# A change to a kernel

A Trainium2 kernel in Tile. Each change is traced through the code before it is run; then its result is given, and at the end why.

## The reference

~~~python
import jax, jax.numpy as jnp
from jax import lax
import numpy as np
D_MODEL = 1024
BATCH = 1
SEQ = 256
DEPTH = 2
CHUNK = 64
N_META = 16
CONV_WIDTH = 31
POOL_WINDOWS = (2, 4, 8, 16)
N_POOL_GROUPS = len(POOL_WINDOWS)
POOL_GROUP = D_MODEL // N_POOL_GROUPS
D_FF = 2816
N_EXPERTS = 8
TOP_K = 2
D_FF_EXPERT = 3584
N_MIX_A = (DEPTH + 1) // 2
N_MIX_B = DEPTH // 2
N_DENSE = (DEPTH + 1) // 2
N_MOE = DEPTH // 2
RMS_EPS = 1e-6
LN_EPS = 1e-5
kernel_name = "hybrid_conv_pool_moe_encoder"
def rms_norm(x, g):
    xf = x.astype(jnp.float32)
    y = xf * lax.rsqrt(jnp.mean(xf * xf, axis=-1, keepdims=True) + RMS_EPS)
    return y.astype(x.dtype) * g
def layer_norm(x, g, b):
    xf = x.astype(jnp.float32)
    mu = jnp.mean(xf, axis=-1, keepdims=True)
    var = jnp.mean(jnp.square(xf - mu), axis=-1, keepdims=True)
    y = (xf - mu) * lax.rsqrt(var + LN_EPS)
    return y.astype(x.dtype) * g + b
def conformer_conv(h, w_pw1, b_pw1, w_dw, b_dw, ln_g, ln_b, w_pw2, b_pw2):
    u = h @ w_pw1 + b_pw1
    a, gate = jnp.split(u, 2, axis=-1)
    u = a * jax.nn.sigmoid(gate)
    u = lax.conv_general_dilated(
        u, w_dw[:, None, :].astype(u.dtype),
        window_strides=(1,), padding=((CONV_WIDTH - 1, 0),),
        dimension_numbers=("NWC", "WIO", "NWC"),
        feature_group_count=D_MODEL) + b_dw
    u = jax.nn.silu(layer_norm(u, ln_g, ln_b))
    return u @ w_pw2 + b_pw2
def multiscale_pool(h, w_group, scale):
    B, L, _ = h.shape
    hg = h.reshape(B, L, N_POOL_GROUPS, POOL_GROUP).astype(jnp.float32)
    pos = jnp.arange(L)
    outs = []
    for gi, w in enumerate(POOL_WINDOWS):
        xg = hg[:, :, gi, :]
        cs = jnp.cumsum(xg, axis=1)
        cs_shift = jnp.pad(cs, ((0, 0), (w, 0), (0, 0)))[:, :L]
        count = jnp.minimum(pos + 1, w).astype(jnp.float32)[None, :, None]
        outs.append((cs - cs_shift) / count - xg)
    pooled = jnp.stack(outs, axis=2).astype(h.dtype)
    mixed = jnp.einsum("blgc,gcd->blgd", pooled, w_group)
    return mixed.reshape(B, L, D_MODEL) * scale
def swiglu(h, w_gate, w_up, w_down):
    return (jax.nn.silu(h @ w_gate) * (h @ w_up)) @ w_down
def moe_swiglu(h, w_router, e_gate, e_up, e_down):
    logits = (h @ w_router).astype(jnp.float32)
    top_vals, top_idx = lax.top_k(logits, TOP_K)
    top_w = jax.nn.softmax(top_vals, axis=-1)
    combine = jnp.sum(jax.nn.one_hot(top_idx, N_EXPERTS, dtype=jnp.float32)
                      * top_w[..., None], axis=-2).astype(h.dtype)
    y = jnp.zeros_like(h)
    for e in range(N_EXPERTS):
        y = y + combine[..., e:e + 1] * swiglu(h, e_gate[e], e_up[e], e_down[e])
    return y
def setup_inputs(seed: int = 0) -> dict:
    key = jax.random.key(seed)
    ks = iter(jax.random.split(key, 32))
    D = D_MODEL
    def nrm(shape, fan_in):
        return jax.random.normal(next(ks), shape, jnp.float32) * (fan_in ** -0.5)
    def gain(shape):
        return 1.0 + 0.05 * jax.random.normal(next(ks), shape, jnp.float32)
    def bias(shape):
        return 0.02 * jax.random.normal(next(ks), shape, jnp.float32)
    return {
        "x": jax.random.normal(next(ks), (BATCH, SEQ, D), jnp.float32),
        "meta_tokens": jax.random.normal(next(ks), (N_META, D), jnp.float32),
        "conv_w_pw1": nrm((N_MIX_A, D, 2 * D), D),
        "conv_b_pw1": bias((N_MIX_A, 2 * D)),
        "conv_w_dw": nrm((N_MIX_A, CONV_WIDTH, D), CONV_WIDTH),
        "conv_b_dw": bias((N_MIX_A, D)),
        "conv_ln_g": gain((N_MIX_A, D)),
        "conv_ln_b": bias((N_MIX_A, D)),
        "conv_w_pw2": nrm((N_MIX_A, D, D), D),
        "conv_b_pw2": bias((N_MIX_A, D)),
        "pool_w_group": nrm((N_MIX_B, N_POOL_GROUPS, POOL_GROUP, POOL_GROUP), POOL_GROUP),
        "pool_scale": gain((N_MIX_B, D)),
        "ffn_w_gate": nrm((N_DENSE, D, D_FF), D),
        "ffn_w_up": nrm((N_DENSE, D, D_FF), D),
        "ffn_w_down": nrm((N_DENSE, D_FF, D), D_FF),
        "moe_w_router": nrm((N_MOE, D, N_EXPERTS), D),
        "moe_w_gate": nrm((N_MOE, N_EXPERTS, D, D_FF_EXPERT), D),
        "moe_w_up": nrm((N_MOE, N_EXPERTS, D, D_FF_EXPERT), D),
        "moe_w_down": nrm((N_MOE, N_EXPERTS, D_FF_EXPERT, D), D_FF_EXPERT),
        "mix_norm_g": gain((DEPTH, D)),
        "ffn_norm_g": gain((DEPTH, D)),
        "final_norm_g": gain((D,)),
    }
def reference(x, meta_tokens,
              conv_w_pw1, conv_b_pw1, conv_w_dw, conv_b_dw, conv_ln_g, conv_ln_b,
              conv_w_pw2, conv_b_pw2,
              pool_w_group, pool_scale,
              ffn_w_gate, ffn_w_up, ffn_w_down,
              moe_w_router, moe_w_gate, moe_w_up, moe_w_down,
              mix_norm_g, ffn_norm_g, final_norm_g):
    B = x.shape[0]
    meta = jnp.broadcast_to(meta_tokens[None].astype(x.dtype), (B, N_META, D_MODEL))
    h = jnp.concatenate([meta, x], axis=1)
    for i in range(DEPTH):
        j = i // 2
        hn = rms_norm(h, mix_norm_g[i])
        if i % 2 == 0:
            h = h + conformer_conv(hn, conv_w_pw1[j], conv_b_pw1[j], conv_w_dw[j],
                                   conv_b_dw[j], conv_ln_g[j], conv_ln_b[j],
                                   conv_w_pw2[j], conv_b_pw2[j])
        else:
            h = h + multiscale_pool(hn, pool_w_group[j], pool_scale[j])
        hn = rms_norm(h, ffn_norm_g[i])
        if i % 2 == 0:
            h = h + swiglu(hn, ffn_w_gate[j], ffn_w_up[j], ffn_w_down[j])
        else:
            h = h + moe_swiglu(hn, moe_w_router[j], moe_w_gate[j], moe_w_up[j], moe_w_down[j])
    h = h[:, N_META:]
    return rms_norm(h, final_norm_g)
_drawn_inputs = setup_inputs
def setup_inputs(seed=0):
    import zlib
    import numpy as np
    out = dict(_drawn_inputs(seed))
    spreads = {}
    factors = {'conv_ln_b': 3.159}
    for name, (base, spread) in spreads.items():
        noise = np.random.default_rng([zlib.crc32(name.encode()), seed]).standard_normal(out[name].shape)
        drawn = base * np.exp(spread * noise) if base else spread * noise
        out[name] = __import__('jax').numpy.asarray(drawn.astype(out[name].dtype))
    for name, factor in factors.items():
        out[name] = (out[name] * factor).astype(out[name].dtype)
    return out
~~~

## The kernel

This version passes the check below. Parts that the changes do not touch are left out, as marked.

~~~python
import numpy as np
import concourse.bass as bass
import concourse.tile as tile
from concourse import mybir
F32 = mybir.dt.float32
F32R = mybir.dt.float32r
I32 = mybir.dt.int32
U32 = mybir.dt.uint32
AF = mybir.ActivationFunctionType
OP = mybir.AluOpType
PSUM = bass.MemoryType.PSUM
D = 1024
SEQ = 256
META = 16
T = SEQ + META
KC = D // 128
TAPS = 31
DFF = 2816
FC = DFF // 128
FH = FC // 2
NE = 8
DFE = 3584
FT = DFE // 512
WINDOWS = (2, 4, 8, 16)
RMS_EPS = 1e-6
LN_EPS = 1e-5
RAW, RAW_BUFS = 2048, 9
UNIT, W_BUFS = 1024, 6
PE_TAPS = ((4, 11), (5, TAPS), (6, TAPS), (7, TAPS))
DG = 8
POOL_AFTER = (2, 4, 6, 7)
COLS = {}
_o = 0
for _n, _w in (("b_pw1", 16), ("w_dw", KC * TAPS), ("b_dw", KC), ("ln_g", KC), ("ln_b", KC),
               ("b_pw2", KC), ("mix_g0", KC), ("mix_g1", KC), ("ffn_g0", KC), ("ffn_g1", KC),
               ("pool_scale", KC), ("w_router", KC * NE)):
    COLS[_n] = slice(_o, _o + _w)
    _o += _w
NSMALL = _o
class Weights:
    def __init__(self, nc, raw_pool, hi_pool, lo_pool, tiles):
        self.nc, self.raw_pool, self.hi_pool, self.lo_pool = nc, raw_pool, hi_pool, lo_pool
        self.tiles, self.units = tiles, []
        for i, (_, sizes) in enumerate(tiles):
            s = 0
            for n in sizes:
                self.units.append((i, s, n))
                s += n
        self.raw, self.done = {}, {}
        self.loaded = self.n_hi = self.n_lo = self.used = self.freed = 0
    def load(self, parts=False):
        if self.loaded == len(self.tiles):
            return
        src, sizes = self.tiles[self.loaded]
        t = self.raw_pool.tile([128, RAW], F32, name="raw")
        s = 0
        for n in sizes if parts else [sum(sizes)]:
            self.nc.sync.dma_start(t[:, s:s + n], src[:, s:s + n])
            s += n
        self.raw[self.loaded] = t
        self.loaded += 1
    def hi(self, upto=None):
        end = min(self.freed + W_BUFS, len(self.units))
        while self.n_hi < (end if upto is None else min(end, upto)):
            i, s, n = self.units[self.n_hi]
            hi = self.hi_pool.tile([128, UNIT], F32R, name="w_hi")
            lo = self.lo_pool.tile([128, UNIT], F32R, name="w_lo")
            self.nc.scalar.copy(hi[:, :n], self.raw[i][:, s:s + n])
            self.done[self.n_hi] = (hi[:, :n], lo[:, :n])
            self.n_hi += 1
    def lo(self):
        while self.n_lo < self.n_hi:
            i, s, n = self.units[self.n_lo]
            hi, lo = self.done[self.n_lo]
            self.nc.vector.tensor_sub(lo, self.raw[i][:, s:s + n], hi.bitcast(F32))
            self.n_lo += 1
            if self.n_lo == len(self.units) or self.units[self.n_lo][0] != i:
                del self.raw[i]
                self.load()
    def next(self):
        self.used += 1
        assert self.used <= self.n_lo
        return self.done.pop(self.used - 1)
    def release(self, n=1):
        self.freed += n
        self.hi()
def body(tc, xT, w_pw1, w_pw2, w_gu, w_dn, w_pool, m_gate, m_up, m_down, small, final_g, out):
    from contextlib import ExitStack
    nc = tc.nc
    PE, ACT, DVE, POOL = nc.tensor, nc.scalar, nc.vector, nc.gpsimd
    ctx = ExitStack()
    def pool(stack, name, bufs=1, **kw):
        return stack.enter_context(tc.tile_pool(name=name, bufs=bufs, reuse_waits="tile", **kw))
    ctx.enter_context(tc.manual_schedule())
    consts = pool(ctx, "consts")
    raw_pool = pool(ctx, "raw", RAW_BUFS)
    hi_pool = pool(ctx, "whi", W_BUFS)
    lo_pool = pool(ctx, "wlo", W_BUFS)
    sm = consts.tile([128, NSMALL], F32)
    nc.scalar.dma_start(sm, small)
    def col(name, i):
        return sm[:, COLS[name]][:, i:i + 1]
    hs = ctx.enter_context(ExitStack())
    hp = pool(hs, "hp", side="right")
    dense = ctx.enter_context(ExitStack())
    act = pool(dense, "act", side="right")
    tmp = pool(dense, "tmp", 2, side="right")
    h = hp.tile([128, KC, T], F32, name="h")
    for k in range(0, KC, 2):
        nc.sync.dma_start(h[:, k:k + 2], xT[:, k:k + 2])
    tiles = []
    for j in range(KC):
        tiles.append((w_pw1[j], [1024, 1024]))
    for j in range(KC // 2):
        tiles.append((w_pw2[j], [1024, 1024]))
    for s in range(2):
        for f in range(FH):
            tiles.append((w_gu[s * FH + f], [1024, 1024]))
        for m in range(KC):
            tiles.append((w_dn[s, m], [768, 640]))
            if s == 1 and m in POOL_AFTER:
                tiles.append((w_pool[POOL_AFTER.index(m)], [512]))
    steps = [(e, f) for e in range(NE) for f in range(FT)]
    def moe_tile(w, i):
        e, f = steps[i]
        for p in range(2):
            tiles.append((w[e, f, p], [1024, 1024]))
    for i in range(len(steps)):
        moe_tile(m_gate, i)
        moe_tile(m_up, i)
        if i:
            moe_tile(m_down, i - 1)
    moe_tile(m_down, len(steps) - 1)
    W = Weights(nc, raw_pool, hi_pool, lo_pool, tiles)
    for i in range(RAW_BUFS):
        W.load(parts=i < 2)
    diff = consts.tile([128, SEQ], F32)
    POOL.iota(diff, pattern=[[1, SEQ]], base=0, channel_multiplier=-1,
              allow_small_or_imprecise_dtypes=True)
    diff_m = consts.tile([META, META], F32)
    POOL.iota(diff_m, pattern=[[1, META]], base=META, channel_multiplier=-1,
              allow_small_or_imprecise_dtypes=True)
    slots = consts.tile([128, 128], F32)
    POOL.iota(slots, pattern=[[1, 128]], base=0, channel_multiplier=0,
              allow_small_or_imprecise_dtypes=True)
    mean = consts.tile([128, 128], F32)
    DVE.memset(mean, 1.0 / D)
    avg = consts.tile([128, 128], F32)
    DVE.memset(avg, 1.0 / 128)
    neg_avg = consts.tile([128, 128], F32)
    DVE.memset(neg_avg, -1.0 / 128)
    ones = consts.tile([128, 128], F32)
    DVE.memset(ones, 1.0)
    eps = consts.tile([128, 2], F32)
    DVE.memset(eps[:, 0:1], RMS_EPS)
    DVE.memset(eps[:, 1:2], LN_EPS)
    ident = consts.tile([128, 128], F32)
    DVE.tensor_scalar(ident, diff[:, :128], 0.0, None, op0=OP.is_equal)
    before = consts.tile([128, 128], F32)
    DVE.tensor_scalar(before, diff[:, :128], 0.0, None, op0=OP.is_gt)
    wr = consts.tile([128, KC, NE], F32)
    spare = consts.tile([128, 1], F32)
    def table(func):
        ACT.activation(spare, eps[:, 0:1], func)
    def rsqrt(dst, ms, e, scratch, n, p=128):
        ev = RMS_EPS if e == 0 else LN_EPS
        s = scratch.tile([p, n], F32, name="rs_s", bufs=1)
        ACT.activation(s, ms, AF.Sqrt, bias=eps[:p, e:e + 1])
        r0 = scratch.tile([p, n], F32, name="rs_r", bufs=1)
        DVE.reciprocal(r0, s)
        t1 = scratch.tile([p, n], F32, name="rs_t", bufs=1)
        DVE.scalar_tensor_tensor(t1, r0, -0.5, r0, op0=OP.mult, op1=OP.mult)
        DVE.scalar_tensor_tensor(t1, ms, ev, t1, op0=OP.add, op1=OP.mult)
        DVE.scalar_tensor_tensor(dst, t1, 1.5, r0, op0=OP.add, op1=OP.mult)
    def mm3(ps, w, x, first, last):
        PE.matmul(ps, lhsT=w[0], rhs=x[0], start=first, stop=False)
        PE.matmul(ps, lhsT=w[0], rhs=x[1], start=False, stop=False)
        PE.matmul(ps, lhsT=w[1], rhs=x[0], start=False, stop=last)
    xh = act.tile([128, KC, T], F32R, name="xh")
    xl = act.tile([128, KC, T], F32R, name="xl")
    rstd = act.tile([128, T], F32, name="rstd")
    def split(hi, lo, src):
        ACT.copy(hi, src)
        DVE.tensor_sub(lo, src, hi.bitcast(F32))
    def scaled_hi(k, src, g):
        ACT.activation(xh[:, k], src, AF.Copy, scale=g)
    def scaled_lo(k, src, g):
        DVE.scalar_tensor_tensor(xl[:, k], src, g, xh[:, k].bitcast(F32), op0=OP.mult,
                                 op1=OP.subtract)
    def blocks(w, n):
        return [t.rearrange("p (k m) -> p k m", k=n) for t in w]
    def column(psum, behind):
        ps = psum.tile([128, T], F32, name="mm")
        wh, wl = blocks(W.next(), KC)
        for k in range(KC):
            mm3(ps, (wh[:, k], wl[:, k]), (xh[:, k], xl[:, k]), k == 0, k == KC - 1)
        W.release()
        behind(ps)
        W.lo()
    def square(src, **kw):
        sq = tmp.tile([128, T], F32, name="sq", bufs=4)
        ACT.activation(sq, src, AF.Square, **kw)
        return sq
    def add_mean(ps, n, x):
        PE.matmul(ps, lhsT=mean, rhs=x, start=(n == 0), stop=(n == KC - 1))
    with ExitStack() as cs:
        cv = pool(cs, "cv", side="right")
        dg_pool = pool(cs, "dg", 4, side="right")
        psum = pool(cs, "cps", 5, space=PSUM)
        pstat = pool(cs, "cst", 1, space=PSUM)
        u = cv.tile([128, KC, TAPS - 1 + T], F32, name="u")
        v = cv.tile([128, KC, T], F32, name="v")
        POOL.memset(u[:, :, :TAPS - 1], 0.0)
        for k in range(KC):
            scaled_hi(k, h[:, k], col("mix_g0", k))
            scaled_lo(k, h[:, k], col("mix_g0", k))
        W.hi(1)
        W.lo()
        ms = pstat.tile([128, T], F32, name="ms")
        active, done, tap_i = [], [], [0]
        def taps(n):
            for _ in range(n):
                if not active:
                    return
                tap_i[0] += 1
                i = tap_i[0] % min(len(active), 3)
                c, j = active[i]
                w = col("w_dw", c * TAPS + j)
                if j == 0:
                    DVE.tensor_scalar(v[:, c], u[:, c, 0:T], w, col("b_dw", c), op0=OP.mult,
                                      op1=OP.add)
                else:
                    DVE.scalar_tensor_tensor(v[:, c], u[:, c, j:j + T], w, v[:, c], op0=OP.mult,
                                             op1=OP.add)
                if j == TAPS - 1:
                    done.append(c)
                    active.pop(i)
                else:
                    active[i] = (c, j + 1)
        pe_taps = [(c, j) for c, n in PE_TAPS for j in range(n)]
        pe_taps = [pe_taps[i:i + DG] for i in range(0, len(pe_taps), DG)]
        diags = []
        def build_diags():
            if not pe_taps:
                return
            group = pe_taps.pop(0)
            t = dg_pool.tile([128, DG, 128], F32, name="dg")
            for i, (c, j) in enumerate(group):
                ACT.activation(t[:, i], ident, AF.Copy, scale=col("w_dw", c * TAPS + j))
            diags.append((group, t))
        sig = {}
        def glu_gate(c, ps):
            if c == 0:
                W.hi(2)
                W.lo()
                for k in range(KC):
                    add_mean(ms, k, square(h[:, k]))
                rsqrt(rstd, ms, 0, tmp, T)
                W.hi()
                W.lo()
            a = tmp.tile([128, T], F32, name="hn")
            DVE.tensor_mul(a, ps, rstd)
            sig[c] = tmp.tile([128, T], F32, name="sig")
            ACT.activation(sig[c], a, AF.Sigmoid, bias=col("b_pw1", KC + c))
        def glu(c, ps):
            b = tmp.tile([128, T], F32, name="hn")
            DVE.tensor_mul(b, ps, rstd)
            DVE.scalar_tensor_tensor(u[:, c, TAPS - 1:], b, col("b_pw1", c), sig.pop(c), op0=OP.add,
                                     op1=OP.mult)
        on_pe = dict(PE_TAPS)
        for c in range(KC):
            column(psum, lambda ps: glu_gate(c, ps))
            taps(2)
            column(psum, lambda ps: glu(c, ps))
            if c not in on_pe:
                active.append((c, 0))
            taps(3)
            if c >= 4:
                build_diags()
        mu = pstat.tile([128, T], F32, name="mu")
        msq = pstat.tile([128, T], F32, name="ms")
        z0 = cv.tile([128, T], F32, name="z0")
        z = lambda c: z0 if c == 0 else v[:, c]
        cm, n_sum, shifted = [], [0], []
        def shift():
            while cm and done:
                c = done.pop(0)
                DVE.tensor_sub(z(c), v[:, c], cm[0])
                shifted.append((c, square(z(c))))
        def sums():
            while shifted:
                c, sq = shifted.pop(0)
                add_mean(msq, n_sum[0], sq)
                add_mean(mu, n_sum[0], z(c))
                n_sum[0] += 1
        pc = {}
        while diags:
            group, t = diags.pop(0)
            for i, (c, j) in enumerate(group):
                if j == 0:
                    pc[c] = psum.tile([128, T], F32, name="mm")
                whole = on_pe[c] == TAPS
                end = j == on_pe[c] - 1
                PE.matmul(pc[c], lhsT=t[:, i], rhs=u[:, c, j:j + T], start=(j == 0),
                          stop=end and not whole)
                if end:
                    b = col("b_dw", c)
                    if whole:
                        PE.matmul(pc[c], lhsT=neg_avg, rhs=v[:, 0], start=False, stop=True)
                        shifted.append((c, square(pc[c], bias=b)))
                    ACT.activation(v[:, c], pc[c], AF.Identity, bias=b)
                    if not whole:
                        active.append((c, on_pe[c]))
                    elif not cm:
                        cm.append(pstat.tile([128, T], F32, name="cm"))
                        PE.matmul(cm[0], lhsT=avg, rhs=v[:, 0], start=True, stop=True)
            build_diags()
            taps(DG)
            shift()
            if len(shifted) > 1:
                sums()
        taps(KC * TAPS)
        shift()
        table(AF.Sqrt)
        sums()
        d2 = tmp.tile([128, T], F32, name="hn")
        ACT.activation(d2, mu, AF.Square)
        var = tmp.tile([128, T], F32, name="sig")
        DVE.tensor_sub(var, msq, d2)
        rsqrt(rstd, var, 1, tmp, T)
        table(AF.Silu)
        dr = cv.tile([128, T], F32, name="dr")
        DVE.tensor_mul(dr, mu, rstd)
        for k in range(KC):
            n = tmp.tile([128, T], F32, name="hn")
            DVE.tensor_mul(n, z(k), rstd)
            DVE.tensor_sub(n, n, dr)
            s = tmp.tile([128, T], F32, name="sig")
            ACT.activation(s, n, AF.Silu, scale=col("ln_g", k), bias=col("ln_b", k))
            split(xh[:, k], xl[:, k], s)
        def mixed(m, ps):
            DVE.scalar_tensor_tensor(h[:, m], ps, col("b_pw2", m), h[:, m], op0=OP.add, op1=OP.add)
        ws = [blocks(W.next(), KC) for _ in range(4)]
        ps4 = [psum.tile([128, T], F32, name="mm") for _ in range(4)]
        for k in range(KC):
            for m in range(4):
                wh, wl = ws[m]
                mm3(ps4[m], (wh[:, k], wl[:, k]), (xh[:, k], xl[:, k]), k == 0, k == KC - 1)
        W.release(4)
        for m in range(4):
            mixed(m, ps4[m])
        W.lo()
        for m in range(4, KC):
            column(psum, lambda ps: mixed(m, ps))
    h3 = h[:, :, META:]
    toks = ((0, META, 128), (1, META + 128, 128), (2, 0, META))
    po = pool(dense, "po", side="right")
    y_t = po.tile([128, 2, D], F32, name="y_t")
    y_m = po.tile([META, D], F32, name="y_m")
    band = po.tile([128, 4, SEQ], F32R, name="band")
    band_m = po.tile([META, 4, META], F32R, name="band_m")
    def make_band(dst, diff, n, scratch):
        c0 = scratch.tile([n[0], n[1]], F32, name="b0", bufs=1)
        eq = scratch.tile([n[0], n[1]], F32, name="b1", bufs=1)
        DVE.tensor_scalar(eq, diff, 0.0, None, op0=OP.is_equal)
        for i, w in enumerate(WINDOWS):
            DVE.tensor_scalar(c0, diff, 0.0, 1.0 / w, op0=OP.is_ge, op1=OP.mult)
            DVE.scalar_tensor_tensor(c0, diff, float(w), c0, op0=OP.is_lt, op1=OP.mult)
            DVE.tensor_sub(dst[:, i], c0, eq)
    with ExitStack() as cs:
        ff = pool(cs, "ff", side="right")
        psum = pool(cs, "fps", 3, space=PSUM)
        pstat = pool(cs, "fst", 1, space=PSUM)
        ppool = pool(cs, "fpt", 2, space=PSUM)
        gh = ff.tile([128, FH, T], F32R, name="gh")
        gl = ff.tile([128, FH, T], F32R, name="gl")
        ms = pstat.tile([128, T], F32, name="ms")
        for k in range(KC):
            scaled_hi(k, h[:, k], col("ffn_g0", k))
            scaled_lo(k, h[:, k], col("ffn_g0", k))
        sl = {}
        def gate(s, f, ps):
            if s == 0 and f == 0:
                for k in range(KC):
                    add_mean(ms, k, square(h[:, k]))
                rsqrt(rstd, ms, 0, tmp, T)
            a = tmp.tile([128, T], F32, name="hn")
            DVE.tensor_mul(a, ps, rstd)
            sl[f] = tmp.tile([128, T], F32, name="sig")
            ACT.activation(sl[f], a, AF.Silu)
        def up(f, ps):
            b = tmp.tile([128, T], F32, name="hn")
            DVE.tensor_mul(b, ps, rstd)
            DVE.tensor_mul(b, b, sl.pop(f))
            split(gh[:, f], gl[:, f], b)
        st = pstat.tile([128, 3], F32, name="st")
        sqs = {}
        def pool_sums(m):
            for b, t0, n in toks:
                PE.matmul(st[:n, b:b + 1], lhsT=sqs[m][:, t0:t0 + n], rhs=mean[:, 0:1],
                          start=(m == 0 and b == 0), stop=(m == KC - 1 and b == 2),
                          skip_group_check=True)
        def pool_products(g):
            wh, wl = blocks(W.next(), 2)
            pt = ppool.tile([128, 2, 256], F32, name="pt")
            pm = ppool.tile([META, 256], F32, name="pm", bufs=1)
            for b, t0, n in toks:
                ps = pm if b == 2 else pt[:, b]
                for c in range(2):
                    k = 2 * g + c
                    x = (xh[:, k, t0:t0 + n], xl[:, k, t0:t0 + n])
                    mm3(ps, x, (wh[:, c], wl[:, c]), c == 0, c == 1)
            W.release()
            d = slice(g * 256, g * 256 + 256)
            ACT.copy(y_t[:, :, d], pt)
            ACT.copy(y_m[:, d], pm)
            W.lo()
        for s in range(2):
            for f in range(FH):
                column(psum, lambda ps: gate(s, f, ps))
                column(psum, lambda ps: up(f, ps))
            if s == 0:
                make_band(band, diff, (128, SEQ), ff)
                make_band(band_m, diff_m, (META, META), ff)
                for k in range(KC):
                    DVE.tensor_scalar(wr[:, k], sm[:, COLS["w_router"]][:, k * NE:(k + 1) * NE],
                                      col("ffn_g1", k), None, op0=OP.mult)
            else:
                table(AF.Sqrt)
            for m in range(KC):
                ps = psum.tile([128, T], F32, name="mm")
                for k0, n in ((0, 6), (6, 5)):
                    wh, wl = blocks(W.next(), n)
                    for k in range(n):
                        mm3(ps, (wh[:, k], wl[:, k]), (gh[:, k0 + k], gl[:, k0 + k]),
                            k0 + k == 0, k0 + k == FH - 1)
                    W.release()
                    if k0 == 0:
                        W.lo()
                DVE.tensor_add(h[:, m], ps, h[:, m])
                if s == 1:
                    g = col("mix_g1", m)
                    scaled_hi(m, h[:, m], g)
                    scaled_lo(m, h[:, m], g)
                    sqs[m] = square(h[:, m])
                W.lo()
                if s == 1:
                    if m:
                        pool_sums(m - 1)
                    if m in POOL_AFTER and m < KC - 1:
                        pool_products(POOL_AFTER.index(m))
        pool_sums(KC - 1)
        pool_products(3)
        rst = po.tile([128, 3], F32, name="rst")
# ... lines 455 to 457 left out
    xth = res.tile([128, 2, D], F32R, name="xth")
    xtl = res.tile([128, 2, D], F32R, name="xtl")
    rc = res.tile([128, 2, NE, 2], F32, name="rc")
    posm = res.tile([128, 2, NE], F32, name="posm")
    cnt_i = res.tile([128, 1], I32, name="cnt_i")
    rt = pool(ctx, "rt")
    with ExitStack() as cs:
        yp = pool(cs, "yp", side="right")
        psum = pool(cs, "pps", 2, space=PSUM)
        ptr = pool(cs, "ptr", 4, space=PSUM)
        pacc = pool(cs, "pacc", 1, space=PSUM)
        yh, yl = (t.rearrange("p k t -> p (k t)")[:, :2 * D].rearrange("p (b d) -> p b d", b=2)
                  for t in (xh, xl))
        ymh = yp.tile([META, D], F32R, name="ymh")
        yml = yp.tile([META, D], F32R, name="yml")
        lgT = pacc.tile([NE, SEQ], F32, name="lgT")
        sst = pacc.tile([128, 2], F32, name="sst")
        tr = {}
        def weigh(d):
            d = slice(d * 512, d * 512 + 512)
            for hi, lo, src, r in ((yh[:, 0, d], yl[:, 0, d], y_t[:, 0, d], rst[:, 0:1]),
                                   (yh[:, 1, d], yl[:, 1, d], y_t[:, 1, d], rst[:, 1:2]),
                                   (ymh[:, d], yml[:, d], y_m[:, d], rst[:META, 2:3])):
                ACT.activation(hi, src, AF.Copy, scale=r)
                DVE.scalar_tensor_tensor(lo, src, r, hi.bitcast(F32), op0=OP.mult, op1=OP.subtract)
        def window(m):
            d = slice(m * 128, m * 128 + 128)
            g = m // 2
            ps = psum.tile([128, SEQ], F32, name="po")
            PE.matmul(ps, lhsT=yh[:, 0, d], rhs=band[:, g], start=True, stop=False)
            PE.matmul(ps, lhsT=yl[:, 0, d], rhs=band[:, g], start=False, stop=False)
            PE.matmul(ps[:, 128:], lhsT=yh[:, 1, d], rhs=band[:, g, :128], start=False, stop=False)
            PE.matmul(ps[:, 128:], lhsT=yl[:, 1, d], rhs=band[:, g, :128], start=False, stop=False)
            PE.matmul(ps[:, :META], lhsT=ymh[:, d], rhs=band_m[:, g], start=False, stop=False)
            PE.matmul(ps[:, :META], lhsT=yml[:, d], rhs=band_m[:, g], start=False, stop=True)
            DVE.scalar_tensor_tensor(h3[:, m], ps, col("pool_scale", m), h3[:, m],
                                     op0=OP.mult, op1=OP.add)
            sq = tmp.tile([128, T], F32, name="sq", bufs=4)[:, :SEQ]
            ACT.activation(sq, h3[:, m], AF.Square)
            return sq
        def to_tokens(m, sq):
            PE.matmul(lgT, lhsT=wr[:, m], rhs=h3[:, m], start=(m == 0), stop=(m == KC - 1))
            for t in range(2):
                if m % 4 == 0:
                    tr[t] = ptr.tile([128, 512], F32, name="tr")
                PE.transpose(tr[t][:, m % 4 * 128:(m % 4 + 1) * 128],
                             h3[:, m, t * 128:(t + 1) * 128], ident)
            for t in range(2):
                PE.matmul(sst[:, t:t + 1], lhsT=sq[:, t * 128:(t + 1) * 128], rhs=mean[:, 0:1],
                          start=(m == 0 and t == 0), stop=(m == KC - 1 and t == 1),
                          skip_group_check=True)
        def token_split(half):
            s = slice(half * 512, half * 512 + 512)
            for t in range(2):
                split(xth[:, t, s], xtl[:, t, s], tr[t])
        weigh(0)
        last = None
        for m in range(KC):
            if m == 2:
# ... lines 517 to 524 left out
        lgs = rt.tile([NE, SEQ], F32, name="lgs")
        DVE.tensor_copy(lgs, lgT)
        pl = psum.tile([128, 2, NE], F32, name="po")
        for t in range(2):
            PE.transpose(pl[:, t], lgs[:, t * 128:(t + 1) * 128], ident[:NE, :NE])
        lg = rt.tile([128, 2, NE], F32, name="lg")
        DVE.tensor_copy(lg, pl)
        m8 = rt.tile([128, 2, 8], F32, name="m8")
        ix = rt.tile([128, 2, 8], U32, name="ix")
        ixf = rt.tile([128, 2, 8], F32, name="ixf")
# ... lines 535 to 538 left out
        oh = rt.tile([128, 2, 2, NE], F32, name="oh")
        sel = rt.tile([128, 2, NE], F32, name="sel")
        for t in range(2):
            for r in range(2):
                DVE.tensor_scalar(oh[:, t, r], slots[:, :NE], ixf[:, t, r:r + 1], None,
                                  op0=OP.is_equal)
        DVE.tensor_add(sel, oh[:, :, 0], oh[:, :, 1])
        pp = psum.tile([128, 3, NE], F32, name="po")
        PE.matmul(pp[:, 0], lhsT=before, rhs=sel[:, 0], start=True, stop=True)
        PE.matmul(pp[:, 1], lhsT=before, rhs=sel[:, 1], start=True, stop=False)
        PE.matmul(pp[:, 1], lhsT=ones, rhs=sel[:, 0], start=False, stop=True)
        PE.matmul(pp[:, 2], lhsT=ones, rhs=sel[:, 0], start=True, stop=False)
        PE.matmul(pp[:, 2], lhsT=ones, rhs=sel[:, 1], start=False, stop=True)
        token_split(1)
        DVE.scalar_tensor_tensor(posm, pp[:, 0:2], 1.0, sel, op0=OP.add, op1=OP.mult)
        DVE.tensor_scalar(posm, posm, -1.0, None, op0=OP.add)
        mst = rt.tile([128, 2], F32, name="mst")
        DVE.tensor_copy(mst, sst)
        mxc = rt.tile([128, 1], F32, name="mxc")
        DVE.reduce_max(mxc, pp[:, 2], axis=mybir.AxisListType.X)
        DVE.tensor_copy(cnt_i, mxc)
    def factors_of_tokens():
        rst = rt.tile([128, 2], F32, name="rst3")
        rsqrt(rst, mst, 0, rt, 2)
        dl = rt.tile([128, 2], F32, name="dl")
        DVE.tensor_sub(dl, m8[:, :, 1], m8[:, :, 0])
        DVE.tensor_mul(dl, dl, rst)
        ex = rt.tile([128, 2], F32, name="ex")
        ACT.activation(ex, dl, AF.Exp)
        den = rt.tile([128, 2], F32, name="den")
        DVE.tensor_scalar(den, ex, 1.0, None, op0=OP.add)
        wt = rt.tile([128, 2, 2], F32, name="wt")
        DVE.reciprocal(wt[:, :, 0], den)
        DVE.tensor_mul(wt[:, :, 1], wt[:, :, 0], ex)
        for t in range(2):
            DVE.tensor_scalar(rc[:, t, :, 0], oh[:, t, 0], wt[:, t, 0:1], None, op0=OP.mult)
            DVE.scalar_tensor_tensor(rc[:, t, :, 0], oh[:, t, 1], wt[:, t, 1:2], rc[:, t, :, 0],
                                     op0=OP.mult, op1=OP.add)
            DVE.tensor_copy(rc[:, t, :, 1], rst[:, t:t + 1].to_broadcast([128, NE]))
        table(AF.Silu)
    dense.close()
    hs.close()
    yacc = pool(ctx, "acc").tile([128, 2, D], F32, name="yacc")
    def assign(P, e, base):
        for t in range(2):
            if base:
                DVE.tensor_scalar(P[:, t], slots, float(base), posm[:, t, e:e + 1], op0=OP.add,
                                  op1=OP.is_equal)
            else:
                DVE.tensor_scalar(P[:, t], slots, posm[:, t, e:e + 1], None, op0=OP.is_equal)
    def gather(P, e, pm, xgh, xgl, PT, cr, base):
        def features(kk):
            ps = pm.tile([128, 512], F32, name="m")
# ... lines 592 to 599 left out
            for k in range(2):
                g = col("ffn_g1", kk + k)
                s = ps[:, k * 128:(k + 1) * 128]
                ACT.activation(xgh[:, kk + k], s, AF.Copy, scale=g)
                DVE.scalar_tensor_tensor(xgl[:, kk + k], s, g, xgh[:, kk + k].bitcast(F32),
                                         op0=OP.mult, op1=OP.subtract)
        def factors():
            ps = pm.tile([128, 512], F32, name="m")
            for t in range(2):
                PE.transpose(ps[:, t * 128:(t + 1) * 128], P[:, t].bitcast(F32), ident)
            for t in range(2):
                PE.matmul(ps[:, 256:258], lhsT=P[:, t].bitcast(F32), rhs=rc[:, t, e],
                          start=(t == 0), stop=(t == 1))
            ACT.copy(PT, ps[:, :256])
            DVE.tensor_copy(cr, ps[:, 256:258])
        return ([lambda: assign(P, e, base)]
                + [lambda kk=kk: features(kk) for kk in range(0, KC, 2)] + [factors])
    def scatter(py, PT, cr, pm, ws):
        yh = ws.tile([128, D], F32R, name="yh", bufs=1)
        yl = ws.tile([128, D], F32R, name="yl", bufs=1)
        def weigh(s):
            ACT.activation(yh[:, s], py[:, s], AF.Copy, scale=cr[:, 0:1])
            DVE.scalar_tensor_tensor(yl[:, s], py[:, s], cr[:, 0:1], yh[:, s].bitcast(F32),
                                     op0=OP.mult, op1=OP.subtract)
        def add(t, s):
            ps = pm.tile([128, 512], F32, name="m")
            PE.matmul(ps, lhsT=PT[:, t * 128:(t + 1) * 128], rhs=yh[:, s], start=True, stop=False)
            PE.matmul(ps, lhsT=PT[:, t * 128:(t + 1) * 128], rhs=yl[:, s], start=False, stop=True)
            DVE.tensor_add(yacc[:, t, s], ps, yacc[:, t, s])
# ... lines 629 to 631 left out
    with ExitStack() as cs:
# ... lines 633 to 637 left out
        experts, side = {}, []
        def beside():
            W.release()
            if side:
                side.pop(0)()
            W.lo()
        def start_expert(e):
            P = ws.tile([128, 2, 128], F32R, name="P")
            x = tuple(ws.tile([128, KC, 128], F32R, name=n) for n in ("xgh", "xgl"))
            PT = ws.tile([128, 256], F32R, name="PT")
            cr = ws.tile([128, 2], F32, name="cr")
            experts[e] = (*x, PT, cr)
            return gather(P, e, pm, *x, PT, cr, 0)
        def project(ps, e, mid=None):
            xgh, xgl = experts[e][:2]
            for k in range(KC):
                if k % 2 == 0:
                    wh, wl = blocks(W.next(), 2)
                if k == 4 and mid:
                    mid()
                PE.matmul(ps, lhsT=xgh[:, k], rhs=wh[:, k % 2], start=(k == 0), stop=False)
                PE.matmul(ps, lhsT=xgl[:, k], rhs=wh[:, k % 2], start=False, stop=False)
                PE.matmul(ps, lhsT=xgh[:, k], rhs=wl[:, k % 2], start=False, stop=(k == KC - 1))
                if k % 2 and k < KC - 1:
                    beside()
        def flip(h_t):
            ps = pm.tile([128, 512], F32, name="m")
            for j in range(4):
                PE.transpose(ps[:, j * 128:(j + 1) * 128], h_t[:, j * 128:(j + 1) * 128], ident)
            hh = ws.tile([128, 512], F32R, name="hh")
            hl = ws.tile([128, 512], F32R, name="hl")
            split(hh, hl, ps)
            return hh, hl
        def down(py, hh, hl, f):
            for j in range(4):
                wh, wl = W.next()
                a, b = hh[:, j * 128:(j + 1) * 128], hl[:, j * 128:(j + 1) * 128]
                first, last = f == 0 and j == 0, f == FT - 1 and j == 3
                for s in range(2):
                    s = slice(s * 512, s * 512 + 512)
                    PE.matmul(py[:, s], lhsT=a, rhs=wh[:, s], start=first, stop=False)
                    PE.matmul(py[:, s], lhsT=b, rhs=wh[:, s], start=False, stop=False)
                    PE.matmul(py[:, s], lhsT=a, rhs=wl[:, s], start=False, stop=last)
                beside()
# ... lines 682 to 689 left out
        prev = py = None
        for e, f in steps:
            pg = pg_pool.tile([128, 512], F32, name="pg")
# ... lines 693 to 695 left out
            sl = ws.tile([128, 512], F32, name="sl")
# ... lines 697 to 699 left out
            pu = pu_pool.tile([128, 512], F32, name="pu")
            project(pu, e)
            ht = ws.tile([128, 512], F32, name="ht")
# ... lines 703 to 707 left out
            if prev:
                pe, pf = prev[1]
                if pf == 0:
                    py = py_pool.tile([128, D], F32, name="py")
# ... lines 712 to 720 left out
    with tc.If(count > 128), ExitStack() as cs:
# ... lines 722 to 725 left out
        for e in range(NE):
            P = ws.tile([128, 2, 128], F32R, name="P")
            xg = ws.tile([128, KC, 128], F32, name="xg")
            xgh = ws.tile([128, KC, 128], F32R, name="xgh")
            xgl = ws.tile([128, KC, 128], F32R, name="xgl")
            PT = ws.tile([128, 256], F32R, name="PT")
            cr = ws.tile([128, 2], F32, name="cr")
# ... lines 733 to 735 left out
            py = py_pool.tile([128, D], F32, name="py")
            for f in range(FT):
                prod = []
                for src in (m_gate, m_up):
                    ps = pm.tile([128, 512], F32, name="p")
                    for k in range(KC):
                        if k % 4 == 0:
                            w = wp.tile([128, 2048], F32, name="w")
# ... lines 744 to 747 left out
                sl = ws.tile([128, 512], F32, name="sl")
                ACT.activation(sl, prod[0], AF.Silu, scale=cr[:, 1:2])
                ht = ws.tile([128, 512], F32, name="ht")
                DVE.scalar_tensor_tensor(ht, prod[1], cr[:, 1:2], sl, op0=OP.mult, op1=OP.mult)
                ps = pm.tile([128, 512], F32, name="m")
                for j in range(4):
                    PE.transpose(ps[:, j * 128:(j + 1) * 128], ht[:, j * 128:(j + 1) * 128], ident)
                hT = ws.tile([128, 512], F32, name="hT")
                ACT.copy(hT, ps)
                for j in range(4):
                    if j % 2 == 0:
                        w = wp.tile([128, 2, D], F32, name="w")
# ... lines 760 to 767 left out
    with ExitStack() as cs:
        fp = pool(cs, "fin", 2)
        grow = fp.tile([128, D], F32, name="grow", bufs=1)
        nc.scalar.dma_start(grow, bass.AP(tensor=final_g.tensor, offset=final_g.offset,
                                          ap=[[0, 128], [1, D]]))
        for t in range(2):
            o = fp.tile([128, D], F32, name="o")
            ssq = fp.tile([128, 1], F32, name="ssq")
            ACT.activation(o, yacc[:, t], AF.Square, accum_out=ssq)
            mst = fp.tile([128, 1], F32, name="mst")
            DVE.tensor_scalar(mst, ssq, 1.0 / D, None, op0=OP.mult)
            r = fp.tile([128, 1], F32, name="r")
            rsqrt(r, mst, 0, fp, 1)
            o2 = fp.tile([128, D], F32, name="o2")
# ... lines 782 to 816 left out
def kernel(**inputs):
    import concourse.bacc as bacc
    from concourse.bass_utils import run_bass_kernel_spmd
    nc = bacc.Bacc("TRN2", target_bir_lowering=False, num_devices=1)
    arrays = layout({n: np.asarray(v) for n, v in inputs.items()})
    aps = {n: nc.dram_tensor(n, a.shape, mybir.dt.from_np(a.dtype), kind="ExternalInput").ap()
           for n, a in arrays.items()}
    out = nc.dram_tensor("out_0", (SEQ, D), F32, kind="ExternalOutput").ap()
    with tile.TileContext(nc) as tc:
        body(tc, out=out, **aps)
    r = run_bass_kernel_spmd(nc, [arrays], core_ids=[0])
    return r.results[0]["out_0"].reshape(1, SEQ, D)
~~~

## The check

Each version is built for the chip and then run in the instruction-level simulator with its race detector on. The run must end, and the outputs must be finite and agree with the reference within bounds. A version can fail by a data race, a semaphore race, a deadlock, NaN or inf, wrong values, a read of memory that it has not written, or a refusal by the build. The simulator fills memory that was never written with NaN and refuses most reads of bytes that still belong to an earlier tile. Tile gives a tile its slot at its first write; tiles of one tag take their slots in the order in which the code first writes them, while other ready work may be reordered; a deadlock over slots is found when the kernel is built. The race detector takes semaphore waits and drains, with what follows from them, as order. Queue order serves between TensorE's matmuls and transposes, except in the row-tile case below; on another engine it does not order a compute instruction's write after an earlier compute instruction's read, whatever the distance. It also counts as data races, when nothing orders them, two engines on one PSUM bank and 32-partition quadrant, reads included; two matmuls from different row tiles of one tiling mode into one bank and quadrant; and two Pool instructions in which different Q7 cores both read or both write the same 16 partitions, the cores being counted from each operand's start partition. A wait on an engine's compute instruction covers its earlier compute instructions. Most reads of SBUF or PSUM bytes last written under another tensor's name are refused, padding included.

## Change 1, to the kernel above

~~~diff
--- before.py
+++ after.py
@@ -26,7 +26,7 @@
 LN_EPS = 1e-5
 RAW, RAW_BUFS = 2048, 9
 UNIT, W_BUFS = 1024, 6
-PE_TAPS = ((4, 11), (5, TAPS), (6, TAPS), (7, TAPS))
+PE_TAPS = ((4, 7), (5, TAPS), (6, TAPS), (7, TAPS))
 DG = 8
 POOL_AFTER = (2, 4, 6, 7)
 COLS = {}
@@ -189,11 +189,11 @@
                                  op1=OP.subtract)
     def blocks(w, n):
         return [t.rearrange("p (k m) -> p k m", k=n) for t in w]
-    def column(psum, behind):
+    def column(psum, behind, x=(xh, xl)):
         ps = psum.tile([128, T], F32, name="mm")
         wh, wl = blocks(W.next(), KC)
         for k in range(KC):
-            mm3(ps, (wh[:, k], wl[:, k]), (xh[:, k], xl[:, k]), k == 0, k == KC - 1)
+            mm3(ps, (wh[:, k], wl[:, k]), (x[0][:, k], x[1][:, k]), k == 0, k == KC - 1)
         W.release()
         behind(ps)
         W.lo()
@@ -205,7 +205,8 @@
         PE.matmul(ps, lhsT=mean, rhs=x, start=(n == 0), stop=(n == KC - 1))
     with ExitStack() as cs:
         cv = pool(cs, "cv", side="right")
-        dg_pool = pool(cs, "dg", 4, side="right")
+        dgs = cs.enter_context(ExitStack())
+        dg_pool = pool(dgs, "dg", 4, side="right")
         psum = pool(cs, "cps", 5, space=PSUM)
         pstat = pool(cs, "cst", 1, space=PSUM)
         u = cv.tile([128, KC, TAPS - 1 + T], F32, name="u")
@@ -216,6 +217,8 @@
             scaled_lo(k, h[:, k], col("mix_g0", k))
         W.hi(1)
         W.lo()
+        for k in range(KC):
+            ACT.activation(v[:, k], h[:, k], AF.Square)
         ms = pstat.tile([128, T], F32, name="ms")
         active, done, tap_i = [], [], [0]
         def taps(n):
@@ -251,13 +254,10 @@
         sig = {}
         def glu_gate(c, ps):
             if c == 0:
-                W.hi(2)
                 W.lo()
                 for k in range(KC):
-                    add_mean(ms, k, square(h[:, k]))
+                    add_mean(ms, k, v[:, k])
                 rsqrt(rstd, ms, 0, tmp, T)
-                W.hi()
-                W.lo()
             a = tmp.tile([128, T], F32, name="hn")
             DVE.tensor_mul(a, ps, rstd)
             sig[c] = tmp.tile([128, T], F32, name="sig")
@@ -274,7 +274,7 @@
             column(psum, lambda ps: glu(c, ps))
             if c not in on_pe:
                 active.append((c, 0))
-            taps(3)
+            taps(2)
             if c >= 4:
                 build_diags()
         mu = pstat.tile([128, T], F32, name="mu")
@@ -323,6 +323,10 @@
         shift()
         table(AF.Sqrt)
         sums()
+        dgs.close()
+        sx = pool(cs, "sx", side="right")
+        sh = sx.tile([128, KC, T], F32R, name="sh")
+        slo = sx.tile([128, KC, T], F32R, name="slo")
         d2 = tmp.tile([128, T], F32, name="hn")
         ACT.activation(d2, mu, AF.Square)
         var = tmp.tile([128, T], F32, name="sig")
@@ -331,27 +335,33 @@
         table(AF.Silu)
         dr = cv.tile([128, T], F32, name="dr")
         DVE.tensor_mul(dr, mu, rstd)
-        for k in range(KC):
-            n = tmp.tile([128, T], F32, name="hn")
-            DVE.tensor_mul(n, z(k), rstd)
-            DVE.tensor_sub(n, n, dr)
-            s = tmp.tile([128, T], F32, name="sig")
-            ACT.activation(s, n, AF.Silu, scale=col("ln_g", k), bias=col("ln_b", k))
-            split(xh[:, k], xl[:, k], s)
+        s = None
+        for k in range(KC + 1):
+            prev = s
+            if k < KC:
+                n = tmp.tile([128, T], F32, name="hn")
+                DVE.tensor_mul(n, z(k), rstd)
+                DVE.tensor_sub(n, n, dr)
+                s = tmp.tile([128, T], F32, name="sig")
+                ACT.activation(s, n, AF.Silu, scale=col("ln_g", k), bias=col("ln_b", k))
+            if k:
+                split(sh[:, k - 1], slo[:, k - 1], prev)
         def mixed(m, ps):
             DVE.scalar_tensor_tensor(h[:, m], ps, col("b_pw2", m), h[:, m], op0=OP.add, op1=OP.add)
+            scaled_hi(m, h[:, m], col("ffn_g0", m))
+            scaled_lo(m, h[:, m], col("ffn_g0", m))
         ws = [blocks(W.next(), KC) for _ in range(4)]
         ps4 = [psum.tile([128, T], F32, name="mm") for _ in range(4)]
         for k in range(KC):
             for m in range(4):
                 wh, wl = ws[m]
-                mm3(ps4[m], (wh[:, k], wl[:, k]), (xh[:, k], xl[:, k]), k == 0, k == KC - 1)
+                mm3(ps4[m], (wh[:, k], wl[:, k]), (sh[:, k], slo[:, k]), k == 0, k == KC - 1)
         W.release(4)
         for m in range(4):
             mixed(m, ps4[m])
         W.lo()
         for m in range(4, KC):
-            column(psum, lambda ps: mixed(m, ps))
+            column(psum, lambda ps: mixed(m, ps), (sh, slo))
     h3 = h[:, :, META:]
     toks = ((0, META, 128), (1, META + 128, 128), (2, 0, META))
     po = pool(dense, "po", side="right")
@@ -375,9 +385,6 @@
         gh = ff.tile([128, FH, T], F32R, name="gh")
         gl = ff.tile([128, FH, T], F32R, name="gl")
         ms = pstat.tile([128, T], F32, name="ms")
-        for k in range(KC):
-            scaled_hi(k, h[:, k], col("ffn_g0", k))
-            scaled_lo(k, h[:, k], col("ffn_g0", k))
         sl = {}
         def gate(s, f, ps):
             if s == 0 and f == 0:
~~~

### Trace

1. The hunks, in order.
- `PE_TAPS`: column 4's TensorE share goes from 11 taps to 7. This changes `pe_taps`, its groups of `DG` = 8, and `on_pe[4]`.
- `column`: gains `x=(xh, xl)`, used for `rhs`.
- `dg_pool` moves to its own stack `dgs`.
- New ACT squares of `h[:, k]` go into `v[:, k]`, before `ms`.
- `glu_gate`: `W.hi(2)`, the trailing `W.hi()` and `W.lo()` are gone, and `add_mean` reads `v[:, k]`.
- `taps(3)` becomes `taps(2)` after each `glu`.
- After `sums()`, `dgs.close()` runs and pool `sx` with `sh`, `slo` opens.
- The norm loop is skewed by one trip and splits into `sh`, `slo`.
- `mixed` also writes `xh`, `xl` for the FFN, the second projection reads `sh`, `slo`, and the FFN's own scaling loop is removed.

2. Do the weights still arrive without the removed calls? `W.hi(1)` and `W.lo()` give n_hi = n_lo = 1. The first `column` calls `W.next()` (used 1 <= 1), then `W.release()`, which sets freed = 1 and calls `hi()` with end = min(1 + 6, ...) = 7. Units 1 to 6 are therefore copied before `behind(ps)`. The old `W.hi(2)` and the later `W.hi()` found n_hi = 7 and did nothing. The one remaining `W.lo()` takes n_lo to 7. Units 0 to 6 need raw tiles 0 to 3, and 9 are loaded.

3. Squares in `v`: `ACT.activation(v[:, k], h[:, k], AF.Square)` writes all eight columns, F32 in SBUF. `add_mean(ms, k, v[:, k])` reads them in the first `glu_gate`. The first overwrite is tap 0 of column 0, `DVE.tensor_scalar(v[:, c], ...)`, traced after that matmul, so Tile adds the write-after-read wait. Later uses of a column start with a full write (`j == 0` or the Identity copy).

4. Space for `sx`: `sh` and `slo` take 2 * 8 * 272 * 4 = 17408 bytes; `dg` held 4 * 8 * 128 * 4 = 16384. The total is near: consts about 6.6 KB, raw 73728, hi and lo 49152, `hp` 8704, `act` 18496, `tmp` 11 * 1088 = 11968, `cv` 9664 + 8704 + 1088 + 1088 = 20544, `sx` 17408. That is about 206.6 thousand bytes against about 208 KiB, so about 6 thousand remain. `dg` was the last pool opened on the right side, so closing it first keeps stack order.

5. Skewed norm loop, tag `sig` with 2 slots: trip k writes s(k) and then splits s(k-1). At k = 2 the slot of s(0) is needed, and its split was issued in trip 1. At k = 8 only `split(sh[:, 7], slo[:, 7], prev)` runs. No cycle over slots arises, and all eight columns are filled before the projection.

6. `mixed` writes `xh[:, m]` after updating `h[:, m]`. The projection now reads `sh`, `slo`, so nothing still needed is overwritten. The FFN's `column` takes the default `x`, written for m = 0..7. The removed loop computed the same values from the same `h`.

7. The tap schedule. Grouping: column 4 holds flat indices 0..6, column 5 holds 7..37, column 6 holds 38..68, column 7 holds 69..99. The groups number 13, the last with 4 entries. Column 5 ends at index 37, in group 4 (37 // 8), and column 6 ends at 68, in group 8. The old list put column 5's end at index 41, in group 5.

8. At that end these lines run: `PE.matmul(pc[c], lhsT=neg_avg, rhs=v[:, 0], ...)` and then `PE.matmul(cm[0], lhsT=avg, rhs=v[:, 0], ...)`. Both use `v[:, 0]` as traced so far. Has column 0 received all 31 taps by then? The selector is `i = tap_i[0] % min(len(active), 3)`.

9. Column loop by hand.
- c = 0: the first `taps(2)` finds nothing; after the append, tap_i 1, 2 go to column 0 (2 taps).
- c = 1: 3, 4 to column 0 (4); after the append, 5 to column 1, 6 to column 0 (5).
- c = 2: 7 to column 1, 8 to column 0 (6); after the append, 9 to column 0 (7), 10 to column 1.
- c = 3: 11 to column 2, 12 to column 0 (8); 13 and 14 to columns 1 and 2.
- c = 4..7: tap_i 15..30, with multiples of three 15, 18, 21, 24, 27, 30, so column 0 has 14.

10. Diagonal loop: `taps(DG)` runs after each group's matmuls. Before group 4, groups 0..3 have issued tap_i 31..62. Multiples of three from 33 to 60 number 10, so column 0 has 24 taps. Column 4 joins behind and does not alter the modulus. Taps 24..30 of column 0 are missing when group 4 reads `v[:, 0]`.

11. Check against the version before: c = 0..3 give 3, 7, 9, 11 taps to column 0, with one more inside the steps (the running count after tap_i = 18 is 11). Tap_i 19..38 add six, giving 17. Groups 0..4 cover tap_i 39..78, whose multiples of three number 14: exactly 31 before group 5. The old constants just met the need, and the new ones fall short by 7.

12. Would a partial mean be harmless, since layer norm cancels a common shift? Columns 0..4 subtract `cm[0]`, and column 5 subtracts the same partial mean P. Column 0's 31st tap falls at the 17th multiple after 30, tap_i = 81, in group 6's taps. Column 6 ends in group 8, after tap_i 94, and column 7 ends in group 12. Their `neg_avg` matmuls read the complete `v[:, 0]`, which later stays intact because `z(0)` is `z0`. They subtract the full mean M. The shifts differ: 6 columns use P, 2 use M, so `mu`, `msq` and the normalised values no longer cancel.

13. Size: M - P is the mean over 128 channels of seven conv taps. With u near 0.5 rms and taps of variance 1/31, it is about 0.5 * sqrt(7/31) / sqrt(128), roughly 0.02, against a conv spread near 0.5. That is about 4 percent of a standard deviation as a common offset on a quarter of the channels. It passes into `h` at around one part in a hundred, and the top-2 router can then choose other experts for near-tied tokens. The kernel otherwise carries hi and lo parts for close to fp32 accuracy.

14. Does anything report this earlier? `v[:, 0]` is written memory with Tile's ordering around each tap, so there is no race and no unwritten read. The partial value is read in trace order. PSUM tags `mm` (5) plus `ms`, `mu`, `cm` make 8 banks, as before.

15. Weighing: weights, space, slots and the moved FFN scaling close. The inconsistent shift follows from the static trace order and holds on every schedule. No build or simulator check sees it, so finite but wrong outputs are the expected first failure. The only uncertainty is the width of the bound.

Verdict before the run: it gives wrong values (chance of passing: 6 in 100).

### Result

The version gave wrong values.

~~~text
output 0 (1, 256, 1024): relative error 2.283e-02 (under 2e-2 is asked for); farthest at (0, 206, 773): 0.7201331853866577 for -0.1536204069852829
~~~

## Trying a fix

Steps 8 to 12 of the trace found this fault: column 5 reads `v[:, 0]` seven taps early. The relative error 2.283e-02 against 2e-2 fits that uneven shift. The repair must complete column 0 before the first `neg_avg` matmul, independently of the tap counts.

~~~diff
--- before.py
+++ after.py
@@ -307,4 +307,6 @@
                     b = col("b_dw", c)
                     if whole:
+                        while any(a == 0 for a, _ in active):
+                            taps(1)
                         PE.matmul(pc[c], lhsT=neg_avg, rhs=v[:, 0], start=False, stop=True)
                         shifted.append((c, square(pc[c], bias=b)))
~~~

The loop issues tap_i 63 to 81, which gives column 0 its seven missing taps before both `neg_avg` and `avg` read it. Columns 6 and 7 find it finished. Later groups then pair the squares as (5, 0), (1, 2), (6, 4), (7, 3), so `sq` never holds more than two pending and all eight sums occur. No tile is added. The remaining risk is a second numerical fault behind this one. Chance of passing: 93 in 100.

The patched version passed the check.

The pass confirms that completing column 0 before its first use as the shared mean brings the error within bounds; the patched version was not run on a chip. The patch cures the fault and keeps the change. It gives up overlap: the `neg_avg` matmul of column 5, and TensorE work behind it, wait for taps that had been spread over later groups. A selector in `taps` that favours column 0 is another place to mend.

## Why change 1 failed

The deciding rule comes from the code: layer norm cancels a shift only if all channels share it, so every subtraction must use the same value. Columns 6 and 7 subtract the mean of the finished column 0, so the earlier reads need the finished column too. Before the change, the share in `PE_TAPS` and the pace of `taps` happened to meet that need with nothing to spare; no line enforced it. The order of reads is fixed in the program, so a chip would compute the same wrong shift.

The trace in hindsight. The forecast was right. Steps 8 to 12 decided it. Recounted, these hold: 13 groups, ends at 37 and 68, the 31st tap at tap_i 81, and six columns against two. The space sum also holds: 206540 bytes before padding, against about 208 KiB. In step 11 the words "with one more inside the steps" are a slip: 3, 7, 9 and 11 are running counts and nothing is added to them, so its total of 31 stands. Step 13's size was an estimate, and it left open whether the check's bound would be crossed; the result settles that, narrowly, at 2.283e-02. The patched version adds only the loop before the `neg_avg` matmul and leaves the weight calls, the `sx` pool, the skewed loop and the moved FFN scaling unchanged, so its pass supports steps 2 to 6 for the simulator.

To carry over. When a change alters tap counts or the pace of an interleaved static schedule, count by hand whether each buffer read as a finished value has had its last update issued before every such read. A read placed too early in program order is properly synchronised and still wrong.
